# A change to a kernel

A Trainium2 kernel in raw Bass. Each change is traced through the code before it is run; then its result is given, and at the end why.

## The inputs

From the reference program:

~~~python
D_MODEL = 1024
BATCH = 1
SEQ = 128
DEPTH = 2
DEC_BATCH = 1
DEC_SEQ = 512
PAST_LEN = 128
GRID_W = 64
D_CONV = 512
CONV_WIDTH = 31
N_HEADS = 4
HEAD_DIM = 64
V_DIM = 2 * HEAD_DIM
D_QK = N_HEADS * 2 * HEAD_DIM
D_ATTN = N_HEADS * V_DIM
D_MIX = D_CONV + D_ATTN
D_IN = 2 * D_CONV + 2 * D_QK + D_ATTN
N_EXPERTS = 16
EC_FACTOR = 2
D_EXPERT = 1024
ROPE_BASE = 10000.0
ROPE_AXIS = HEAD_DIM // 2
EPS = 1e-6
Q_BLOCK = 128
kernel_name = "hymba_conformer_diffattn_ec_dit_step"
_drawn_inputs = setup_inputs
def setup_inputs(seed: int = 0) -> dict:
    key = jax.random.key(seed)
    ks = jax.random.split(key, 32)
    def nrm(k, shape, scale):
        return jax.random.normal(k, shape, jnp.float32) * scale
    gain = lambda k, shape: 1.0 + nrm(k, shape, 0.01)
    return {
        "x_prompt": nrm(ks[0], (BATCH, SEQ, D_MODEL), 1.0),
        "x_sample": nrm(ks[1], (DEC_BATCH, DEC_SEQ, D_MODEL), 1.0),
        "c": nrm(ks[2], (DEC_BATCH, D_MODEL), 1.0),
        "cache_k": nrm(ks[3], (DEC_BATCH, DEPTH, PAST_LEN, N_HEADS, 2, HEAD_DIM), 1.0),
        "cache_v": nrm(ks[4], (DEC_BATCH, DEPTH, PAST_LEN, N_HEADS, V_DIM), 1.0),
        "c_ctx": nrm(ks[5], (D_MODEL,), 1.0),
        "norm1_g": gain(ks[6], (DEPTH, D_MODEL)),
        "w_mod": nrm(ks[7], (DEPTH, D_MODEL, 6 * D_MODEL), 0.5 * D_MODEL ** -0.5),
        "b_mod": nrm(ks[8], (DEPTH, 6 * D_MODEL), 0.02),
        "w_in": nrm(ks[9], (DEPTH, D_MODEL, D_IN), D_MODEL ** -0.5),
        "conv_w": nrm(ks[10], (DEPTH, CONV_WIDTH, D_CONV), CONV_WIDTH ** -0.5),
        "conv_b": nrm(ks[11], (DEPTH, D_CONV), 0.02),
        "conv_ln_g": gain(ks[12], (DEPTH, D_CONV)),
        "conv_ln_b": nrm(ks[13], (DEPTH, D_CONV), 0.02),
        "lambda_q1": nrm(ks[14], (DEPTH, HEAD_DIM), 0.1),
        "lambda_k1": nrm(ks[15], (DEPTH, HEAD_DIM), 0.1),
        "lambda_q2": nrm(ks[16], (DEPTH, HEAD_DIM), 0.1),
        "lambda_k2": nrm(ks[17], (DEPTH, HEAD_DIM), 0.1),
        "subln_g": gain(ks[18], (DEPTH, V_DIM)),
        "w_out": nrm(ks[19], (DEPTH, D_MIX, D_MODEL), D_MIX ** -0.5),
        "norm2_g": gain(ks[20], (DEPTH, D_MODEL)),
        "w_router": nrm(ks[21], (DEPTH, D_MODEL, N_EXPERTS), D_MODEL ** -0.5),
        "w_gate": nrm(ks[22], (DEPTH, N_EXPERTS, D_MODEL, D_EXPERT), D_MODEL ** -0.5),
        "w_up": nrm(ks[23], (DEPTH, N_EXPERTS, D_MODEL, D_EXPERT), D_MODEL ** -0.5),
        "w_down": nrm(ks[24], (DEPTH, N_EXPERTS, D_EXPERT, D_MODEL), D_EXPERT ** -0.5),
        "final_norm_g": gain(ks[25], (D_MODEL,)),
    }
def setup_inputs(seed=0):
    import zlib
    import numpy as np
    out = dict(_drawn_inputs(seed))
    spreads = {}
    factors = {'norm1_g': 5.74,
     'conv_b': 6.766,
     'conv_ln_g': 8.0,
     'conv_ln_b': 8.0,
     'lambda_k2': 2.717,
     'subln_g': 8.0,
     'norm2_g': 6.4,
     'final_norm_g': 5.554}
    for name, (base, spread) in spreads.items():
        noise = np.random.default_rng([zlib.crc32(name.encode()), seed]).standard_normal(out[name].shape)
        drawn = base * np.exp(spread * noise) if base else spread * noise
        out[name] = __import__('jax').numpy.asarray(drawn.astype(out[name].dtype))
    for name, factor in factors.items():
        out[name] = (out[name] * factor).astype(out[name].dtype)
    return out
~~~

## The kernel

This version passes the check below. Parts that the changes do not touch are left out, as marked.

~~~python
import math
from contextlib import ExitStack
import numpy as np
import concourse.bass as bass
from concourse import mybir
D = 1024
DEPTH = 2
N_CTX, N_LAT, PAST = 128, 512, 128
N_TOK = N_CTX + N_LAT
H, HD = 4, 64
VD = 2 * HD
D_CONV, TAPS = 512, 31
# ... lines 13 to 18 left out
P = 128
KD = D // P
TILES = N_TOK // P
CH = D_CONV // P
HALO = TAPS // 2
U_LEN = HALO + N_CTX + HALO + N_LAT + HALO
C_LEN = N_CTX + HALO + N_LAT
# ... lines 26 to 28 left out
SLOTS = 6
MAP_STEP = BANK + 3 * P
MOD_ORDER = (0, 1, 2, 3, 4, 5, 10, 11, 6, 7, 8, 9)
MOD_FIRST = 4
# ... lines 33 to 40 left out
MOD_SLOTS = ((2, 3), (1, 0))
UNIT_SLOTS = ((2, 3, 4, 5, 1, 0), (1, 0, 4, 5, 3, 2))
OUT_SLOTS = ((1, 0), (3, 2))
MOD_LIST = ([(0, m) for m in MOD_ORDER] + [(1, m) for m in MOD_ORDER[:MOD_FIRST]],
            [(1, m) for m in MOD_ORDER[MOD_FIRST:]])
MOD_EARLY = (MOD_FIRST, 0)
# ... lines 47 to 49 left out
C_BMOD, C_N1, C_N2, C_CB, C_LG, C_LB, C_SUB, C_ALL = 0, 48, 56, 64, 68, 72, 76, 77
class Signal:
    def __init__(self, sem, per_layer, unit=1):
        self.sem, self.per_layer, self.unit = sem, per_layer, unit
    def at(self, layer, n):
        return self.sem, (n + layer * self.per_layer) * self.unit
def build(nc, x_prompt, x_sample, c, cache_k, cache_v, c_ctx, norm1_g, w_mod, b_mod, w_in, conv_w, conv_b,
# ... lines 57 to 61 left out
    AX = mybir.AxisListType.X
    lam_init = [0.8 - 0.6 * math.exp(-0.3 * l) for l in range(DEPTH)]
    ctx = ExitStack()
    with ctx:
        def sb(name, shape, dt=f32):
            return ctx.enter_context(nc.sbuf_tensor(name, shape, dt))
        def signal(name, per_layer=0, unit=1):
            return Signal(ctx.enter_context(nc.semaphore(name)), per_layer, unit)
# ... lines 70 to 72 left out
        free_slots = ring[:, SLOTS - 2:SLOTS, :].rearrange("p s n -> p (s n)")
        mix = sb("mix", [P, KD, N_TOK])
# ... lines 75 to 86 left out
        x_all = qk_flat.rearrange("p (t n) -> p t n", t=TILES)
        mix_flat = mix[:, :, :].rearrange("p k n -> p (k n)")
# ... lines 89 to 92 left out
        conv_tmp = sb("conv_tmp", [P, 2, C_LEN])
# ... lines 94 to 96 left out
        rope_tmp = free_slots[:, o:o + H * N_LAT].rearrange("p (b n) -> p b n", b=H)
        prob = free_slots[:, o:o + 4 * N_TOK].rearrange("p (b c n) -> p b c n", b=2, c=2)
        a_row = free_slots[:, o + 4 * N_TOK:o + 6 * N_TOK].rearrange("p (b n) -> p b n", b=2)
        a_col = free_slots[:, o + 6 * N_TOK:o + 7 * N_TOK]
        conv_rstd = rope_tmp[:, 0:2, :].rearrange("p b n -> p (b n)")[:, 0:C_LEN]
        gate1_cols = free_slots[:, 0:2 * D].rearrange("p (v k n) -> p v k n", v=2, k=KD)
        gate2_cols = free_slots[:, o + 7 * N_TOK:o + 7 * N_TOK + KD * CAP].rearrange("p (k n) -> p k n", k=KD)
        assert o + 7 * N_TOK + KD * CAP <= 2 * UNIT and 2 * D <= o
        o_tok = sb("o_tok", [P, 2, H, VD])
        o_sq = conv_tmp[:, 1, 0:BANK].rearrange("p (h n) -> p h n", h=H)
        cos_sb = sb("cos_sb", [P, N_LAT])
# ... lines 108 to 110 left out
        gate2 = sb("gate2", [CAP, D])
        scale2_x = sb("scale2_x", [P, KD, CAP])
        shift2_x = sb("shift2_x", [P, KD, CAP])
        ident = sb("ident", [P, P])
# ... lines 115 to 123 stand in the diff
        lam_prod = o_tok_flat[:, DEPTH * 4 * HD:DEPTH * 6 * HD].rearrange("p (l f n) -> p l f n", l=DEPTH, f=2)
        cond_silu = sb("cond_silu", [P, KD, STRIP])
        mod_rows = x_tile[:, 0, 0:BANK]
        pair_sum = sb("pair_sum", [P, 2])
        lam_e = sb("lam_e", [P, DEPTH, 2])
# ... lines 129 to 131 left out
        mod = sb("mod", [P, DEPTH, 6 * KD, 2])
        scale1 = sb("scale1", [P, DEPTH, KD, 2])
        scale2 = sb("scale2", [P, KD, 2])
        ssq = sb("ssq", [P, TILES + 1])
        mean_sq = sb("mean_sq", [P, TILES + 1])
        rstd = sb("rstd", [P, TILES + 1])
# ... lines 138 to 149 left out
        pick_space = qk_flat[0:EXPERTS, 4 * D:4 * D + N_TOK + 3 * CAP]
        aff_t = pick_space[:, 0:N_TOK]
        top_v = pick_space[:, N_TOK:N_TOK + CAP]
        top_f = pick_space[:, N_TOK + CAP:N_TOK + 2 * CAP]
        top_i = pick_space[:, N_TOK + 2 * CAP:N_TOK + 3 * CAP].bitcast(u32)
        row_idx = sb("row_idx", [CAP, EXPERTS], u32)
        gsel = sb("gsel", [CAP, EXPERTS])
        ps = ctx.enter_context(nc.psum_tensor("ps", [P, 8, BANK], f32))
        consts_ready = signal("consts_ready")
# ... lines 159 to 175 stand in the diff
        mod_rows_done = signal("mod_rows_done", len(MOD_LIST[0]))
        mod_rows_copied = signal("mod_rows_copied", len(MOD_LIST[0]))
        mod_cols_done = signal("mod_cols_done", len(MOD_LIST[0]))
        mod1_ready = signal("mod1_ready", 1)
        mod2_ready = signal("mod2_ready", 1)
        tile_loaded = [signal(f"tile_loaded{t}", 1, 16) for t in range(TILES)]
        x_loaded = [signal(f"x_loaded{b}", 3 - b, 16) for b in range(2)]
# ... lines 183 to 192 stand in the diff
        glu_ready = signal("glu_ready", CH)
        rope_ready = signal("rope_ready", 2)
        conv_ready = signal("conv_ready", CH)
        keys_transposed = signal("keys_transposed", 1)
# ... lines 197 to 199 left out
        centred = signal("centred", CH)
        squared = signal("squared", CH)
        square_used = signal("square_used", CH)
        conv_std_ready = signal("conv_std_ready", 1)
        conv_normed = signal("conv_normed", CH)
# ... lines 205 to 249 left out
        gain_loaded = signal("gain_loaded", unit=16)
        y_ready = signal("y_ready")
        y_stored = signal("y_stored", unit=16)
        dve_step = signal("dve_step")
        pool_step = signal("pool_step")
        block = ctx.enter_context(nc.Block())
        def halves(bank):
            return ps[:, bank, 0:BLK * CAP].rearrange("p (f n) -> p f n", f=BLK)
        def score_rows(s):
            at = 3 * (s % 2) * BANK
            flat = ps[:, :, :].rearrange("p b n -> p (b n)")
            if s < H:
                return flat[:, at:at + 4 * BANK].rearrange("p (m n) -> p m n", m=2)[:, :, 0:N_CTX]
            return flat[:, at:at + 2 * MAP_STEP].rearrange("p (m n) -> p m n", m=2)[:, :, 0:N_TOK]
        def tokens(t):
            return slice(t * P, (t + 1) * P)
        def vec(t):
            return 0 if t == 0 else 1
# ... lines 268 to 274 stand in the diff
            return slots[:n + 1].count(slots[n])
        def mod_at(l, n):
            u = n - MOD_BLOCK + MOD_EARLY[l]
            return u if n >= MOD_BLOCK and u < len(MOD_LIST[l]) else None
# ... lines 279 to 281 left out
        def _(sp):
            def rows8(w):
                return w.rearrange("(k p) n -> p k n", p=P)
            def proj_unit(l, i):
                sp.dma_start(ring[:, PROJ_SLOTS[l][i % 2], :].rearrange("p (k n) -> p k n", k=KD),
                             rows8(w_in[l])[:, :, PROJ_ORDER[i] * BANK:(PROJ_ORDER[i] + 1) * BANK])\
                  .then_inc(proj_loaded[i % 2].sem, 16)
            def mod_unit(l, u):
                layer, m = MOD_LIST[l][u]
                sp.dma_start(ring[:, mod_slot(l, u), :].rearrange("p (k n) -> p k n", k=KD),
                             rows8(w_mod[layer])[:, :, m * BANK:(m + 1) * BANK])\
                  .then_inc(mod_loaded[mod_slot(l, u)].sem, 16)
            def out_unit(l, half):
                sp.dma_start(ring[:, OUT_SLOTS[l][half], :].rearrange("p (k n) -> p k n", k=KD // 2),
# ... lines 296 to 301 left out
            def expert_unit(l, e, i):
                kk = KD if i < 4 else KD // 2
                sp.dma_start(ring[:, UNIT_SLOTS[l][i], :].rearrange("p (k n) -> p k n", k=kk), expert_src(l, e, i))\
                  .then_inc(expert_loaded[i].sem, 16)
            sp.dma_start(cond_rows[0:KD, :], c_ctx.rearrange("(k p) -> k p", p=P)).then_inc(cond_loaded.sem, 16)
            sp.dma_start(cond_rows[KD:2 * KD, :], c[0].rearrange("(k p) -> k p", p=P)).then_inc(cond_loaded.sem, 16)
            for l in range(DEPTH):
                first, units = MOD_EARLY[l], len(MOD_LIST[l])
# ... lines 310 to 323 stand in the diff
                for i in range(2, 4):
                    sp.wait_ge(*proj_done.at(l, block_no(i - 2, BLK - 1) + 1))
                    proj_unit(l, i)
                for n in range(MOD_BLOCK, BLOCKS):
                    u = mod_at(l, n)
                    if u is not None and u + 2 < units:
                        sp.wait_ge(*mod_rows_done.at(l, u + 1))
                        mod_unit(l, u + 2)
                    if n == 3 * BLK - 1:
                        sp.wait_ge(*proj_done.at(l, n + 1))
                        proj_unit(l, 4)
                    if n == 4 * BLK - 1:
                        sp.wait_ge(*proj_done.at(l, n + 1))
                        out_unit(l, 0)
                sp.wait_ge(*proj_done.at(l, BLOCKS))
                out_unit(l, 1)
                for i in range(6):
                    if i < 2:
                        sp.wait_ge(*mod_rows_done.at(l, units - 1 + i))
                    elif i == 2:
                        sp.wait_ge(*pv_done.at(l, ATT))
                        sp.wait_ge(*gates_transposed.at(l, 2))
                    elif i == 4:
                        sp.wait_ge(*out_lo_used.at(l, 1))
                    elif i == 5:
                        sp.wait_ge(*out_done.at(l, TILES))
                    expert_unit(l, 0, i)
                with sp.Fori(1, EXPERTS) as e:
                    for i in range(6):
                        sp.wait_ge(*expert_used.at(l, e * 6 + (i - 5)))
                        expert_unit(l, e, i)
        @block.tensor
        def _(pe):
# ... lines 357 to 370 stand in the diff
                    for h in range(H):
# ... lines 372 to 377 stand in the diff
                    pe.wait_ge(*mod_rows_copied.at(l, u))
                w = ring[:, mod_slot(l, u), :].rearrange("p (k n) -> p k n", k=KD)
                for k in range(KD):
                    c = k % 4
                    last = nc.tensor.matmul(ps[c * STRIP:(c + 1) * STRIP, 6, :], cond_silu[:, k, :], w[:, k, :],
                                            start=(k < 4), stop=(k >= 4))
                last.then_inc(mod_rows_done.sem, 1)
            def modulation_cols(l, u):
                pe.wait_ge(*mod_rows_copied.at(l, u + 1))
                for b in range(BLK):
                    col = 2 * (u * BLK + b)
                    last = nc.tensor.matmul(ps[:, 7, col:col + 2], mod_rows[:, tokens(b)], pair_sum[:],
                                            start=True, stop=True)
                last.then_inc(mod_cols_done.sem, 1)
            def block_modulation(l, n):
                u = mod_at(l, n - 1)
                if u is not None:
                    modulation_cols(l, u)
                u = mod_at(l, n)
# ... lines 397 to 435 stand in the diff
                    if l == 0:
                        pe.wait_ge(*past_copied.at(0, 1))
                    for c0, c1, bank in ((LAT0, C_LEN, 1), (0, N_CTX, 3)):
                        for j in range(CH):
                            last = nc.tensor.matmul(ps[:, bank, 0:c1 - c0], ones[:], acc[:, j, c0:c1],
                                                    start=(j == 0), stop=(j == CH - 1))
                    last.then_inc(mean_ready.sem, 1)
                def conv_squares():
                    for j in range(CH):
                        pe.wait_ge(*squared.at(l, j + 1))
                        if j == 0:
                            pe.wait_ge(*centred.at(l, CH))
                        for c0, c1, bank in ((LAT0, C_LEN, 5), (0, N_CTX, 3)):
                            last = nc.tensor.matmul(ps[:, bank, 0:c1 - c0], ones[:], conv_tmp[:, j % 2, c0:c1],
                                                    start=(j == 0), stop=(j == CH - 1))
# ... lines 451 to 524 left out
                pe.wait_ge(*centred.at(l, CH))
# ... lines 526 to 575 left out
                def aff_transpose(i):
# ... lines 577 to 579 left out
                    nc.tensor.transpose(ps[0:EXPERTS, 7, 0:P], aff[:], ident[:]).then_inc(aff_transposed.sem, 1)
# ... lines 581 to 634 left out
                def down(e):
                    pe.wait_ge(*result_taken.at(l, e + 1))
                    for half in range(2):
# ... lines 638 to 640 left out
                        for kk in range(KD // 2):
                            k = half * (KD // 2) + kk
                            for n in range(2):
                                last = nc.tensor.matmul(ps[0:CAP, 4 + n, :], hid[:, k, :],
                                                        w[:, kk, n * BANK:(n + 1) * BANK],
# ... lines 646 to 652 left out
        @block.scalar
        def _(act):
            for src, at in ((b_mod, C_BMOD), (norm1_g, C_N1), (norm2_g, C_N2), (conv_b, C_CB),
                            (conv_ln_g, C_LG), (conv_ln_b, C_LB), (subln_g, C_SUB)):
# ... lines 657 to 665 stand in the diff
            def copy_mod_rows(l, u):
                act.wait_ge(*mod_rows_done.at(l, u + 1))
                if l + u > 0:
# ... lines 669 to 695 stand in the diff
                    if i == 0:
                        if b == 0:
                            act.wait_ge(*halo_zero.at(l, 1))
                        nc.scalar.activation(u[:, b, HALO + LAT0:HALO + LAT0 + N_LAT], lat, ACT.Copy)
                        last = nc.scalar.activation(u[:, b, HALO:HALO + N_CTX], con, ACT.Copy)
                    elif i == 1:
                        if b >= 2:
                            act.wait_ge(*glu_ready.at(l, b - 1))
                        nc.scalar.activation(conv_tmp[:, b % 2, LAT0:C_LEN], lat, ACT.Sigmoid)
                        last = nc.scalar.activation(conv_tmp[:, b % 2, 0:N_CTX], con, ACT.Sigmoid)
                    else:
                        dst, scale = (k_t, 1.0) if i == 2 else (q_t, HD ** -0.5)
                        nc.scalar.activation(dst[:, b, N_CTX:N_TOK], lat, ACT.Copy, scale=scale)
                        last = nc.scalar.activation(dst[:, b, 0:N_CTX], con, ACT.Copy, scale=scale)
# ... lines 710 to 715 stand in the diff
                        if j >= 2:
                            act.wait_ge(*square_used.at(l, j - 1))
                        for c0, c1 in ((0, N_CTX), (LAT0, C_LEN)):
                            last = nc.scalar.activation(conv_tmp[:, j % 2, c0:c1], acc[:, j, c0:c1], ACT.Square)
                        last.then_inc(squared.sem, 1)
                def conv_std():
                    act.wait_ge(*square_used.at(l, CH))
                    act.wait_ge(*rope_ready.at(l, 2))
                    for c0, c1, bank in ((LAT0, C_LEN, 5), (0, N_CTX, 3)):
                        last = nc.scalar.activation(conv_rstd[:, c0:c1], ps[:, bank, 0:c1 - c0], ACT.Sqrt,
                                                    scale=1.0 / D_CONV, bias=eps[:])
                    last.then_inc(conv_std_ready.sem, 1)
                for t in range(TILES):
                    n = 4 * BLK + t
                    act.wait_ge(*proj_done.at(l, n + 1))
                    nc.scalar.activation(v_tok[:, t, :], ps[:, 2 * (n % 3), :], ACT.Copy).then_inc(proj_copied.sem, 1)
                    if mod_at(l, n) is not None:
                        copy_mod_rows(l, mod_at(l, n))
# ... lines 734 to 737 left out
                for j in range(CH):
                    act.wait_ge(*conv_normed.at(l, j + 1))
                    for cols, src in ((slice(0, N_CTX), slice(0, N_CTX)), (slice(N_CTX, N_TOK), slice(LAT0, C_LEN))):
                        last = nc.scalar.activation(mix[:, j, cols], acc[:, j, src], ACT.Silu,
                                                    scale=par_cols[:, l, C_LG + j:C_LG + j + 1],
                                                    bias=par_cols[:, l, C_LB + j:C_LB + j + 1])
# ... lines 744 to 748 left out
                act.wait_ge(*glu_ready.at(l, CH))
                nc.scalar.activation(key_rows, ps[:, 6, :], ACT.Copy).then_inc(keys_copied.sem, 1)
# ... lines 751 to 753 left out
                def exps(s):
# ... lines 755 to 757 left out
                    for m in range(2):
                        last = nc.scalar.activation(prob[:, b, m, 0:n], score_rows(s)[:, m, :], ACT.Exp,
                                                    bias=neg_m[:, b, m:m + 1], accum_out=row_sum[:, b, m:m + 1])
                    last.then_inc(probs_ready.sem, 1)
                def mix_o(t):
                    act.wait_ge(*o_transposed.at(l, t + 1))
                    nc.scalar.activation(mix[:, CH:KD, tokens(t)], ps[:, 6, :].rearrange("p (h n) -> p h n", h=H),
                                         ACT.Copy, scale=sub_cols[:, l:l + 1]).then_inc(o_mixed.sem, 1)
# ... lines 766 to 789 left out
                def unit_rows(i):
# ... lines 791 to 794 left out
                    nc.scalar.activation(x_norm[:], x_tile[:, i % 2, :], ACT.Square,
                                         accum_out=ssq[:, TILES:TILES + 1]).then_inc(ssq2_ready.sem, 1)
# ... lines 797 to 800 left out
                    act.dma_start(x_unit[tokens(OUT_TILES[i]), :], x_norm[:]).then_inc(unit_stored.sem, 16)
                def h2_hi(i):
# ... lines 803 to 806 left out
                    for k in range(4, KD):
                        last = nc.scalar.activation(h2_t[:, k, :], ps[:, 5, tokens(k - 4)], ACT.Identity,
                                                    scale=scale2[:, k, v:v + 1], bias=mod[:, l, 3 * KD + k, v:v + 1])
                    last.then_inc(h2_hi_ready.sem, 1)
                def router_exp(i):
                    act.wait_ge(*r_max_ready.at(l, i + 1))
                    nc.scalar.activation(r_exp[:], ps[:, 6, 0:EXPERTS], ACT.Exp, bias=r_max[:],
                                         accum_out=r_sum[:]).then_inc(r_exp_ready.sem, 1)
# ... lines 815 to 830 left out
            for t in range(TILES):
                act.wait_ge(*tile_loaded[t].at(DEPTH, 1))
                last = nc.scalar.activation(mix_flat[:, t * D:(t + 1) * D], x_all[:, t, :], ACT.Square,
                                               accum_out=ssq[:, t:t + 1])
            last.then_inc(ssq_ready.sem, 1)
            for t in range(TILES):
                act.wait_ge(*y_ready.at(0, t + 1))
                dst = y_prompt[0] if t == 0 else y_sample[0, (t - 1) * P:t * P, :]
                act.dma_start(dst, x_all[:, t, :]).then_inc(y_stored.sem, 16)
# ... lines 840 to 842 left out
        def _(dve):
            steps = [0]
            def step(ins):
                ins.then_inc(dve_step.sem, 1)
                steps[0] += 1
                return steps[0]
            def own(n):
# ... lines 850 to 862 stand in the diff
                nc.vector.tensor_reduce(lam_e[:], lam_prod, AX, ALU.add).then_inc(lam_summed.sem, 1)
            def setup_past():
                dve.wait_ge(*past_transposed.at(0, 1))
# ... lines 866 to 869 left out
            def setup_constants():
                dve.wait_ge(*lam_exped.at(0, 1))
                for l in range(DEPTH):
                    nc.vector.tensor_scalar(neg_lam[:, l:l + 1], lam_e[:, l, 1:2], lam_e[:, l, 0:1], -lam_init[l],
                                            ALU.subtract, ALU.add)
                    last = nc.vector.tensor_scalar(sub_cols[:, l:l + 1], par_cols[:, l, C_SUB:C_SUB + 1],
                                                   1.0 - lam_init[l], None, ALU.mult)
                last.then_inc(setup_copied.sem, 1)
            setup_columns()
            for l in range(DEPTH):
                def take_mod(at, layer, units):
                    lo, n = units[0] * BLK, len(units) * BLK
                    bias = par_cols[:, layer, C_BMOD + lo:C_BMOD + lo + n].unsqueeze(2).to_broadcast([P, n, 2])
                    src = ps[:, 7, 2 * at * BLK:2 * (at * BLK + n)].rearrange("p (n v) -> p n v", v=2)
                    return nc.vector.tensor_tensor(mod[:, layer, lo:lo + n, :], src, bias, ALU.add)
                def gain(dst, layer, q, at):
                    g = par_cols[:, layer, at:at + KD].unsqueeze(2).to_broadcast([P, KD, 2])
                    return nc.vector.scalar_tensor_tensor(dst, mod[:, layer, q * KD:(q + 1) * KD, :], 1.0, g,
                                                          ALU.add, ALU.mult)
                dve.wait_ge(*ssq_ready.at(l, 1))
                nc.vector.tensor_scalar(mean_sq[:, 0:TILES], ssq[:, 0:TILES], 1.0 / D, EPS,
# ... lines 891 to 913 stand in the diff
                        dst = u[:, b, ucol:ucol + n]
                        last = nc.vector.tensor_tensor(dst, dst, conv_tmp[:, b % 2, col:col + n], ALU.mult)
                    last.then_inc(glu_ready.sem, 1)
                done = [0] * CH
                def taps(chunks, t0, t1):
                    for t in range(t0, t1):
                        for j in chunks:
                            w = conv_cols[:, l, t * CH + j:t * CH + j + 1]
                            src = u[:, j, t:t + C_LEN]
                            if t == 0:
                                dve.wait_ge(*glu_ready.at(l, j + 1))
                                ins = nc.vector.tensor_scalar(acc[:, j, :], src, w,
                                                              par_cols[:, l, C_CB + j:C_CB + j + 1],
                                                              ALU.mult, ALU.add)
                            else:
                                own(done[j])
                                ins = nc.vector.scalar_tensor_tensor(acc[:, j, :], src, w, acc[:, j, :],
                                                                     ALU.mult, ALU.add)
                            if t == TAPS - 1:
                                ins.then_inc(conv_ready.sem, 1)
                            else:
                                done[j] = step(ins)
                def rotate(i):
                    x = (k_t, q_t)[i][:, :, N_CTX:N_TOK]
# ... lines 938 to 941 left out
                    nc.vector.tensor_tensor(x, x, cos_sb[:].unsqueeze(1).to_broadcast([P, H, N_LAT]), ALU.mult)
                    own(step(nc.vector.tensor_tensor(rope_tmp, rope_tmp,
                                                     sin_sb[:].unsqueeze(1).to_broadcast([P, H, N_LAT]), ALU.mult)))
                    nc.vector.tensor_tensor(x, x, rope_tmp, ALU.add).then_inc(rope_ready.sem, 1)
                glu(0)
                glu(1)
                taps((0, 1), 0, TAPS)
                glu(2)
# ... lines 950 to 955 stand in the diff
                if l == 0:
                    setup_past()
                dve.wait_ge(*mean_ready.at(l, 1))
                for j in range(CH):
                    for c0, c1, bank in ((LAT0, C_LEN, 1), (0, N_CTX, 3)):
                        last = nc.vector.scalar_tensor_tensor(acc[:, j, c0:c1], ps[:, bank, 0:c1 - c0], -1.0 / D_CONV,
                                                              acc[:, j, c0:c1], ALU.mult, ALU.add)
# ... lines 963 to 966 left out
                for c0, c1 in ((0, N_CTX), (LAT0, C_LEN)):
                    last = nc.vector.reciprocal(conv_rstd[:, c0:c1], conv_rstd[:, c0:c1])
                own(step(last))
                for j in range(CH):
                    for c0, c1 in ((0, N_CTX), (LAT0, C_LEN)):
                        last = nc.vector.tensor_tensor(acc[:, j, c0:c1], acc[:, j, c0:c1], conv_rstd[:, c0:c1], ALU.mult)
                    last.then_inc(conv_normed.sem, 1)
                first, units = MOD_EARLY[l], len(MOD_LIST[l])
# ... lines 975 to 978 left out
                if l + 1 < DEPTH:
                    own(step(take_mod(first + 8, l + 1, MOD_ORDER[:MOD_FIRST])))
                    gain(scale1[:, l + 1], l + 1, 1, C_N1).then_inc(mod1_ready.sem, 1)
                own(step(gain(scale2[:], l, 4, C_N2)))
                for dst, q, src in ((shift2_x, 3, mod[:, l]), (scale2_x, 0, scale2)):
                    cols = src[:, q * KD:(q + 1) * KD, :]
# ... lines 985 to 1055 left out
                def mean_square(i):
                    dve.wait_ge(*ssq2_ready.at(l, i + 1))
                    nc.vector.tensor_scalar(mean_sq[:, TILES:TILES + 1], ssq[:, TILES:TILES + 1], 1.0 / D, EPS,
                                            ALU.mult, ALU.add).then_inc(mean_sq2_ready.sem, 1)
# ... lines 1060 to 1072 left out
                def affinity(i):
                    dve.wait_ge(*r_exp_ready.at(l, i + 1))
                    own(step(nc.vector.reciprocal(r_sum[:], r_sum[:])))
                    nc.vector.tensor_scalar(aff[:], r_exp[:], r_sum[:], None, ALU.mult).then_inc(aff_ready.sem, 1)
# ... lines 1077 to 1125 left out
                def modulate_picked(e):
# ... lines 1127 to 1131 left out
                    nc.vector.tensor_tensor(dst, src, sc, ALU.mult).then_inc(picked_scaled.sem, 1)
                    dve.wait_ge(*picked_scaled.at(l, e + 1))
                    nc.vector.tensor_tensor(dst, dst, sh, ALU.add).then_inc(picked_ready.sem, 1)
                def gated_hidden(e):
                    for half in range(2):
                        dve.wait_ge(*expert_used.at(l, e * 6 + (2 * half + 2)))
                        dve.wait_ge(*silu_ready.at(l, e * 2 + half + 1))
                        nc.vector.tensor_tensor(hid[:, half * BLK:(half + 1) * BLK, :],
                                                silu_g[:, half, :].rearrange("p (f n) -> p f n", f=BLK),
                                                halves(2 * half + 1), ALU.mult).then_inc(hid_ready.sem, 1)
# ... lines 1142 to 1153 left out
            dve.wait_ge(*ssq_ready.at(DEPTH, 1))
# ... lines 1155 to 1158 left out
            for t in range(TILES):
                nc.vector.scalar_tensor_tensor(x_all[:, t, :], x_all[:, t, :], rstd[:, t:t + 1], gain_rows,
                                               ALU.mult, ALU.mult).then_inc(y_ready.sem, 1)
        @block.gpsimd
        def _(pool):
            steps = [0]
            def step(ins):
                ins.then_inc(pool_step.sem, 1)
# ... lines 1167 to 1195 left out
            for l in range(DEPTH):
                for t in range(TILES):
                    load_x(x_all[:, t, :], l, t, tile_loaded[t])
                pool.wait_ge(*mean_sq_ready.at(l, 1))
                inv_sqrt(rstd[:, 0:TILES], mean_sq[:, 0:TILES], rstd_ready)
                for at in (0, HALO + N_CTX, U_LEN - HALO):
# ... lines 1202 to 1207 stand in the diff
                pool.wait_ge(*cache_stored.at(l, 2))
                load_x(x_tile[:, 1, :], l, OUT_TILES[1], x_loaded[1])
                def o_inv_sqrt(t):
# ... lines 1211 to 1214 left out
                for i in range(TILES):
                    b = i % 2
                    pool.wait_ge(*x2_ready.at(l, i + 1))
                    pool.dma_start(x_res[tokens(OUT_TILES[i]), :], x_tile[:, b, :])\
                        .then_inc(residual_written[b].sem, 16)
                    pool.wait_ge(*mean_sq2_ready.at(l, i + 1))
                    inv_sqrt(rstd[:, TILES:TILES + 1], mean_sq[:, TILES:TILES + 1], rstd2_ready)
# ... lines 1222 to 1287 left out
~~~

## The check

Each version is built for the chip and then run in the instruction-level simulator with its race detector on. The run must end, and the outputs must be finite and agree with the reference within bounds. A version can fail by a data race, a semaphore race, a deadlock, NaN or inf, wrong values, a read of memory that it has not written, or a refusal by the build. The simulator fills memory that was never written with NaN and refuses most reads of bytes that still belong to an earlier tile.

## Change 1, to the kernel above

~~~diff
--- before.py
+++ after.py
@@ -115,9 +115,11 @@
         ones = sb("ones", [P, P])
         conv_cols = sb("conv_cols", [P, DEPTH, TAPS * CH])
         par_cols = sb("par_cols", [P, DEPTH, C_ALL])
-        cond_rows = free_slots[0:2 * KD, 0:P]
-        conv_rows = free_slots[0:TAPS * CH, P:P + DEPTH * P].rearrange("p (l n) -> p l n", l=DEPTH)
-        par_rows = free_slots[0:C_ALL, 3 * P:3 * P + DEPTH * P].rearrange("p (l n) -> p l n", l=DEPTH)
+        setup_rows = conv_tmp[:, :, :].rearrange("p b n -> p (b n)")
+        cond_rows = setup_rows[0:2 * KD, 0:P]
+        conv_rows = setup_rows[0:TAPS * CH, P:P + DEPTH * P].rearrange("p (l n) -> p l n", l=DEPTH)
+        par_rows = setup_rows[0:C_ALL, 3 * P:3 * P + DEPTH * P].rearrange("p (l n) -> p l n", l=DEPTH)
+        row_scale = setup_rows[:, 5 * P:10 * P].rearrange("p (t n) -> p t n", t=TILES)
         past_k = x_norm[:, 0:DEPTH * BANK].rearrange("p (l n) -> p l n", l=DEPTH)
         o_tok_flat = o_tok[:, :, :, :].rearrange("p b h n -> p (b h n)")
         lam_rows = o_tok_flat[:, 0:DEPTH * 4 * HD].rearrange("p (l f n) -> p l f n", l=DEPTH, f=4)
@@ -159,17 +161,22 @@
         cond_loaded = signal("cond_loaded", unit=16)
         rows_loaded = signal("rows_loaded", unit=16)
         misc_loaded = signal("misc_loaded", unit=16)
-        setup_transposed = signal("setup_transposed")
+        cond_transposed = signal("cond_transposed")
+        par_transposed = signal("par_transposed")
+        conv_rows_loaded = signal("conv_rows_loaded", unit=16)
+        conv_w_transposed = signal("conv_w_transposed")
         setup_copied = signal("setup_copied")
         cond_ready = signal("cond_ready")
         lam_summed = signal("lam_summed")
         lam_exped = signal("lam_exped")
         lam_ready = signal("lam_ready")
         par_ready = signal("par_ready")
+        pair_sum_ready = signal("pair_sum_ready")
+        conv_w_ready = signal("conv_w_ready")
         past_transposed = signal("past_transposed")
         past_copied = signal("past_copied")
         proj_loaded = [signal(f"proj_loaded{b}", 3 - b, 16) for b in range(2)]
-        mod_loaded = [signal(f"mod_loaded{s}", unit=16) for s in range(4)]
+        mod_loaded = [signal(f"mod_loaded{s}", unit=16) for s in range(SLOTS)]
         out_loaded = [signal(f"out_loaded{b}", 1, 16) for b in range(2)]
         expert_loaded = [signal(f"expert_loaded{i}", EXPERTS, 16) for i in range(6)]
         expert_used = signal("expert_used", 6 * EXPERTS)
@@ -183,10 +190,12 @@
         ssq_ready = signal("ssq_ready", 1)
         mean_sq_ready = signal("mean_sq_ready", 1)
         rstd_ready = signal("rstd_ready", 1)
-        x_norm_ready = signal("x_norm_ready", TILES)
+        row_scale_ready = signal("row_scale_ready", TILES)
         x_transposed = signal("x_transposed", TILES)
         h_lo_ready = signal("h_lo_ready", TILES)
         h_hi_ready = signal("h_hi_ready", TILES)
+        first_lo_ready = signal("first_lo_ready")
+        first_hi_ready = signal("first_hi_ready")
         halo_zero = signal("halo_zero", 1)
         proj_done = signal("proj_done", BLOCKS)
         proj_copied = signal("proj_copied", BLOCKS)
@@ -268,7 +277,7 @@
         def block_no(i, b):
             return BLOCK_LIST.index((i, b))
         def mod_slot(l, u):
-            return u if u < MOD_EARLY[l] else MOD_SLOTS[l][u % 2]
+            return 2 + u if u < MOD_EARLY[l] else MOD_SLOTS[l][u % 2]
         def mod_loads(l, u):
             slots = [mod_slot(j, v) for j in range(DEPTH) for v in range(len(MOD_LIST[j]))]
             n = l * len(MOD_LIST[0]) + u
@@ -310,14 +319,12 @@
                 for u in range(first):
                     mod_unit(l, u)
                 for i in range(2):
-                    if l == 0:
-                        sp.wait_ge(*mod_rows_done.at(l, i + 1))
-                    else:
+                    if l > 0:
                         sp.wait_ge(*expert_used.at(l - 1, 6 * (EXPERTS - 1) + i + 1))
                     proj_unit(l, i)
                 for u in range(first, first + 2):
                     if l == 0:
-                        sp.wait_ge(*mod_rows_done.at(l, u - 1))
+                        sp.wait_ge(*mod_rows_done.at(l, u - first + 1))
                     else:
                         sp.wait_ge(*expert_used.at(l - 1, 6 * (EXPERTS - 1) + 5 + u))
                     mod_unit(l, u)
@@ -357,14 +364,20 @@
             pe.wait_ge(*consts_ready.at(0, 2))
             pe.wait_ge(*cond_loaded.at(0, 2))
             nc.tensor.transpose(ps[:, 0, 0:2 * KD], cond_rows, ident[0:2 * KD, 0:2 * KD])\
-              .then_inc(setup_transposed.sem, 1)
-            pe.wait_ge(*rows_loaded.at(0, 8))
-            for l in range(DEPTH):
-                nc.tensor.transpose(ps[:, 7, l * TAPS * CH:(l + 1) * TAPS * CH], conv_rows[:, l, :],
-                                    ident[0:TAPS * CH, 0:TAPS * CH])
-                o = DEPTH * TAPS * CH + l * C_ALL
-                last = nc.tensor.transpose(ps[:, 7, o:o + C_ALL], par_rows[:, l, :], ident[0:C_ALL, 0:C_ALL])
-            last.then_inc(setup_transposed.sem, 1)
+              .then_inc(cond_transposed.sem, 1)
+            def par_transposes():
+                pe.wait_ge(*rows_loaded.at(0, 7))
+                for l in range(DEPTH):
+                    last = nc.tensor.transpose(ps[:, 5, l * C_ALL:(l + 1) * C_ALL], par_rows[:, l, :],
+                                               ident[0:C_ALL, 0:C_ALL])
+                last.then_inc(par_transposed.sem, 1)
+            def conv_w_transposes():
+                pe.wait_ge(*conv_rows_loaded.at(0, 1))
+                pe.wait_ge(*h_lo_ready.at(0, TILES))
+                for l in range(DEPTH):
+                    last = nc.tensor.transpose(ps[:, 4, l * TAPS * CH:(l + 1) * TAPS * CH], conv_rows[:, l, :],
+                                               ident[0:TAPS * CH, 0:TAPS * CH])
+                last.then_inc(conv_w_transposed.sem, 1)
             def past_transposes():
                 pe.wait_ge(*misc_loaded.at(0, 4 * DEPTH + 3 * DEPTH + 2))
                 for l in range(DEPTH):
@@ -372,6 +385,7 @@
                         last = nc.tensor.transpose(ps[:, 1 + 4 * l, tokens(h)], past_k[:, l, tokens(h)], ident[:])
                 last.then_inc(past_transposed.sem, 1)
             pe.wait_ge(*cond_ready.at(0, 1))
+            pe.wait_ge(*pair_sum_ready.at(0, 1))
             def modulation_rows(l, u):
                 pe.wait_ge(mod_loaded[mod_slot(l, u)].sem, 16 * mod_loads(l, u))
                 if l + u > 0:
@@ -397,39 +411,49 @@
                 if u is not None:
                     modulation_rows(l, u)
             def transpose_x(l, t):
-                pe.wait_ge(*x_norm_ready.at(l, t + 1))
+                pe.wait_ge(*row_scale_ready.at(l, t + 1))
                 if t >= 3:
                     pe.wait_ge(*h_lo_ready.at(l, t - 2))
                     pe.wait_ge(*h_hi_ready.at(l, t - 2))
                 for k in range(KD):
-                    last = nc.tensor.transpose(ps[:, 2 * (t % 3) + k // 4, tokens(k % 4)],
-                                               x_all[:, t, tokens(k)], ident[:])
+                    last = nc.tensor.matmul(ps[:, 2 * (t % 3) + k // 4, tokens(k % 4)], x_all[:, t, tokens(k)],
+                                            row_scale[:, t, :], start=True, stop=True)
                 last.then_inc(x_transposed.sem, 1)
             for l in range(DEPTH):
                 if l == 0:
-                    pe.wait_ge(*par_ready.at(0, 1))
-                for u in range(MOD_EARLY[l]):
-                    modulation_rows(l, u)
-                    modulation_cols(l, u)
-                    if u == 1:
-                        for t in range(3):
-                            transpose_x(l, t)
-                for t in range(3 if MOD_EARLY[l] else 0, TILES):
-                    transpose_x(l, t)
-                pe.wait_ge(*h_lo_ready.at(l, TILES))
-                pe.wait_ge(*h_hi_ready.at(l, TILES))
+                    for u in range(MOD_FIRST):
+                        if u == MOD_FIRST - 1:
+                            pe.wait_ge(*par_ready.at(0, 1))
+                            for t in range(TILES):
+                                transpose_x(l, t)
+                        modulation_rows(l, u)
+                        modulation_cols(l, u)
+                        if u == 0:
+                            par_transposes()
+                else:
+                    for t in range(TILES):
+                        transpose_x(l, t)
+                    pe.wait_ge(*h_lo_ready.at(l, TILES))
+                    pe.wait_ge(*h_hi_ready.at(l, TILES))
                 for n, (i, b) in enumerate(BLOCK_LIST):
                     if b == 0:
                         pe.wait_ge(*proj_loaded[i % 2].at(l, i // 2 + 1))
                     w = ring[:, PROJ_SLOTS[l][i % 2], :].rearrange("p (k n) -> p k n", k=KD)
                     if n >= 3:
                         pe.wait_ge(*proj_copied.at(l, n - 2))
+                    if l == 0 and n == 2:
+                        pe.wait_ge(*conv_w_ready.at(0, 1))
                     for bank, cols in ((0, slice(N_CTX, N_TOK)), (1, slice(0, N_CTX))):
-                        for k in range(KD):
+                        for kk in range(KD):
+                            k = kk // 2 + (KD // 2) * (kk % 2)
+                            if l == 0 and n == 0 and bank == 0:
+                                pe.wait_ge(*(first_hi_ready if kk % 2 else first_lo_ready).at(0, kk // 2 + 1))
                             last = nc.tensor.matmul(
                                 ps[:, 2 * (n % 3) + bank, 0:cols.stop - cols.start], w[:, k, tokens(b)],
-                                mix[:, k, cols], start=(k == 0), stop=(k == KD - 1))
+                                mix[:, k, cols], start=(kk == 0), stop=(kk == KD - 1))
                     last.then_inc(proj_done.sem, 1)
+                    if l == 0 and n == 0:
+                        conv_w_transposes()
                     block_modulation(l, n)
                 def conv_means():
                     pe.wait_ge(*conv_ready.at(l, CH))
@@ -657,9 +681,9 @@
                 n = src.shape[1] // P
                 act.dma_start(par_rows[at:at + n, :, :], src.rearrange("l (k p) -> k l p", p=P))\
                    .then_inc(rows_loaded.sem, 16)
-            act.dma_start(conv_rows, conv_w.rearrange("l t (k p) -> (t k) l p", p=P)).then_inc(rows_loaded.sem, 16)
+            act.dma_start(conv_rows, conv_w.rearrange("l t (k p) -> (t k) l p", p=P)).then_inc(conv_rows_loaded.sem, 16)
             act.wait_ge(*consts_ready.at(0, 2))
-            act.wait_ge(*setup_transposed.at(0, 1))
+            act.wait_ge(*cond_transposed.at(0, 1))
             nc.scalar.activation(cond_silu[:, :, 0:2].rearrange("p k v -> p v k"),
                                  ps[:, 0, 0:2 * KD].rearrange("p (v k) -> p v k", v=2), ACT.Silu)\
               .then_inc(cond_ready.sem, 1)
@@ -669,27 +693,51 @@
                     act.wait_ge(*mod_cols_done.at(l, u))
                 nc.scalar.activation(mod_rows, ps[:, 6, :], ACT.Copy).then_inc(mod_rows_copied.sem, 1)
             for l in range(DEPTH):
+                def square(t):
+                    act.wait_ge(*tile_loaded[t].at(l, 1))
+                    ins = nc.scalar.activation(mix_flat[:, t * D:(t + 1) * D], x_all[:, t, :], ACT.Square,
+                                               accum_out=ssq[:, t:t + 1])
+                    if t == TILES - 1:
+                        ins.then_inc(ssq_ready.sem, 1)
                 def h_hi(t):
                     act.wait_ge(*x_transposed.at(l, t + 1))
-                    if t == 0:
-                        act.wait_ge(*mod1_ready.at(l, 1))
                     for k in range(4, KD):
                         last = nc.scalar.activation(mix[:, k, tokens(t)], ps[:, 2 * (t % 3) + 1, tokens(k - 4)],
                                                     ACT.Identity, scale=scale1[:, l, k, vec(t):vec(t) + 1],
                                                     bias=mod[:, l, k, vec(t):vec(t) + 1])
                     last.then_inc(h_hi_ready.sem, 1)
-                for t in range(TILES):
-                    act.wait_ge(*tile_loaded[t].at(l, 1))
-                    last = nc.scalar.activation(mix_flat[:, t * D:(t + 1) * D], x_all[:, t, :], ACT.Square,
-                                               accum_out=ssq[:, t:t + 1])
-                last.then_inc(ssq_ready.sem, 1)
-                for m in range(MOD_EARLY[l]):
-                    copy_mod_rows(l, m)
-                for t in range(TILES):
-                    h_hi(t)
+                def first_hi(t):
+                    act.wait_ge(*x_transposed.at(0, t + 1))
+                    nc.scalar.activation(mix[:, 4:KD, tokens(t)],
+                                         ps[:, 2 * (t % 3) + 1, :].rearrange("p (k n) -> p k n", k=4), ACT.Copy)\
+                      .then_inc(h_hi_ready.sem, 1)
+                def modulate_first_hi(k):
+                    for cols, v in ((slice(N_CTX, N_TOK), 1), (slice(0, N_CTX), 0)):
+                        last = nc.scalar.activation(mix[:, k, cols], mix[:, k, cols], ACT.Identity,
+                                                    scale=scale1[:, 0, k, v:v + 1], bias=mod[:, 0, k, v:v + 1])
+                    last.then_inc(first_hi_ready.sem, 1)
                 if l == 0:
-                    act.wait_ge(*lam_summed.at(0, 1))
-                    nc.scalar.activation(lam_e[:], lam_e[:], ACT.Exp).then_inc(lam_exped.sem, 1)
+                    square(0)
+                    square(1)
+                    copy_mod_rows(0, 0)
+                    square(2)
+                    square(3)
+                    copy_mod_rows(0, 1)
+                    square(4)
+                    copy_mod_rows(0, 2)
+                    for t in range(TILES):
+                        first_hi(t)
+                    copy_mod_rows(0, 3)
+                    act.wait_ge(*mod1_ready.at(0, 1))
+                    act.wait_ge(*h_hi_ready.at(0, TILES))
+                    for k in range(4, KD):
+                        modulate_first_hi(k)
+                else:
+                    for t in range(TILES):
+                        square(t)
+                    act.wait_ge(*mod1_ready.at(l, 1))
+                    for t in range(TILES):
+                        h_hi(t)
                 for n, (i, b) in enumerate(BLOCK_LIST):
                     lat, con = ps[:, 2 * (n % 3), :], ps[:, 2 * (n % 3) + 1, 0:N_CTX]
                     act.wait_ge(*proj_done.at(l, n + 1))
@@ -710,6 +758,9 @@
                     last.then_inc(proj_copied.sem, 1)
                     if mod_at(l, n) is not None:
                         copy_mod_rows(l, mod_at(l, n))
+                if l == 0:
+                    act.wait_ge(*lam_summed.at(0, 1))
+                    nc.scalar.activation(lam_e[:], lam_e[:], ACT.Exp).then_inc(lam_exped.sem, 1)
                 def square_conv():
                     for j in range(CH):
                         act.wait_ge(*centred.at(l, j + 1))
@@ -850,13 +901,17 @@
                 dve.wait_ge(dve_step.sem, n)
             def setup_columns():
                 dve.wait_ge(*consts_ready.at(0, 2))
-                nc.vector.tensor_reduce(pair_sum[:], ident[:].rearrange("p (c n) -> p n c", c=4)[:, 0:2, :], AX, ALU.add)
-                dve.wait_ge(*setup_transposed.at(0, 2))
-                nc.vector.tensor_copy(conv_cols[:].rearrange("p l n -> p (l n)"), ps[:, 7, 0:DEPTH * TAPS * CH])
-                nc.vector.tensor_copy(par_cols[:].rearrange("p l n -> p (l n)"),
-                                      ps[:, 7, DEPTH * TAPS * CH:DEPTH * (TAPS * CH + C_ALL)])\
+                nc.vector.tensor_reduce(pair_sum[:], ident[:].rearrange("p (c n) -> p n c", c=4)[:, 0:2, :], AX, ALU.add)\
+                  .then_inc(pair_sum_ready.sem, 1)
+                dve.wait_ge(*par_transposed.at(0, 1))
+                nc.vector.tensor_copy(par_cols[:].rearrange("p l n -> p (l n)"), ps[:, 5, 0:DEPTH * C_ALL])\
                   .then_inc(par_ready.sem, 1)
                 dve.wait_ge(*par_ready.at(0, 1))
+            def setup_conv_w():
+                dve.wait_ge(*conv_w_transposed.at(0, 1))
+                nc.vector.tensor_copy(conv_cols[:].rearrange("p l n -> p (l n)"), ps[:, 4, 0:DEPTH * TAPS * CH])\
+                  .then_inc(conv_w_ready.sem, 1)
+                dve.wait_ge(*conv_w_ready.at(0, 1))
             def setup_lambda():
                 dve.wait_ge(*misc_loaded.at(0, 4 * DEPTH + 3 * DEPTH + 2))
                 own(step(nc.vector.tensor_tensor(lam_prod, lam_rows[:, :, 0:4:2, :], lam_rows[:, :, 1:4:2, :], ALU.mult)))
@@ -891,23 +946,35 @@
                                         ALU.mult, ALU.add).then_inc(mean_sq_ready.sem, 1)
                 dve.wait_ge(*rstd_ready.at(l, 1))
                 for t in range(TILES):
-                    nc.vector.tensor_scalar(x_all[:, t, :], x_all[:, t, :], rstd[:, t:t + 1], None, ALU.mult)\
-                      .then_inc(x_norm_ready.sem, 1)
+                    nc.vector.tensor_scalar(row_scale[:, t, :], ident[:], rstd[:, t:t + 1], None, ALU.mult)\
+                      .then_inc(row_scale_ready.sem, 1)
                 if l == 0:
+                    for t in range(TILES):
+                        dve.wait_ge(*x_transposed.at(l, t + 1))
+                        nc.vector.tensor_copy(mix[:, 0:4, tokens(t)],
+                                              ps[:, 2 * (t % 3), :].rearrange("p (k n) -> p k n", k=4))\
+                          .then_inc(h_lo_ready.sem, 1)
                     dve.wait_ge(*mod_cols_done.at(0, MOD_FIRST))
                     own(step(take_mod(0, 0, MOD_ORDER[:MOD_FIRST])))
                     gain(scale1[:, 0], 0, 1, C_N1).then_inc(mod1_ready.sem, 1)
-                dve.wait_ge(*mod1_ready.at(l, 1))
-                for t in range(TILES):
-                    dve.wait_ge(*x_transposed.at(l, t + 1))
-                    v = vec(t)
+                    dve.wait_ge(*mod1_ready.at(l, 1))
+                    dve.wait_ge(*h_lo_ready.at(0, TILES))
                     for k in range(4):
-                        last = nc.vector.tensor_scalar(mix[:, k, tokens(t)], ps[:, 2 * (t % 3), tokens(k)],
-                                                       scale1[:, l, k, v:v + 1], mod[:, l, k, v:v + 1],
-                                                       ALU.mult, ALU.add)
-                    last.then_inc(h_lo_ready.sem, 1)
-                if l == 0:
-                    setup_lambda()
+                        for cols, v in ((slice(N_CTX, N_TOK), 1), (slice(0, N_CTX), 0)):
+                            last = nc.vector.tensor_scalar(mix[:, k, cols], mix[:, k, cols], scale1[:, 0, k, v:v + 1],
+                                                           mod[:, 0, k, v:v + 1], ALU.mult, ALU.add)
+                        last.then_inc(first_lo_ready.sem, 1)
+                    setup_conv_w()
+                else:
+                    dve.wait_ge(*mod1_ready.at(l, 1))
+                    for t in range(TILES):
+                        dve.wait_ge(*x_transposed.at(l, t + 1))
+                        v = vec(t)
+                        for k in range(4):
+                            last = nc.vector.tensor_scalar(mix[:, k, tokens(t)], ps[:, 2 * (t % 3), tokens(k)],
+                                                           scale1[:, l, k, v:v + 1], mod[:, l, k, v:v + 1],
+                                                           ALU.mult, ALU.add)
+                        last.then_inc(h_lo_ready.sem, 1)
                 def glu(b):
                     dve.wait_ge(*proj_copied.at(l, block_no(1, b) + 1))
                     for ucol, col, n in ((HALO, 0, N_CTX), (HALO + LAT0, LAT0, N_LAT)):
@@ -950,6 +1017,8 @@
                 glu(3)
                 taps((2, 3), 0, TAPS // 2)
                 rotate(0)
+                if l == 0:
+                    setup_lambda()
                 taps((2, 3), TAPS // 2, TAPS)
                 dve.wait_ge(*rope_ready.at(l, 1))
                 rotate(1)
@@ -1202,6 +1271,7 @@
                     last = nc.gpsimd.memset(u[:, :, at:at + HALO], 0.0)
                 last.then_inc(halo_zero.sem, 1)
                 if l == 0:
+                    pool.wait_ge(*mod1_ready.at(0, 1))
                     load_misc()
                 pool.wait_ge(*mod_cols_done.at(l, len(MOD_LIST[l])))
                 load_x(x_tile[:, 0, :], l, OUT_TILES[0], x_loaded[0])
~~~

### Trace

1. Hunks in order.
   - Setup rows move from `free_slots` (ring slots 4, 5) to `conv_tmp`; new `row_scale` also lives there.
   - `setup_transposed` splits into cond, par and conv_w signals; `pair_sum_ready`, `conv_w_ready`, `row_scale_ready`, `first_lo_ready` and `first_hi_ready` appear; `mod_loaded` grows to 6.
   - `mod_slot` gives 2+u for early units; the SP waits change.
   - PE: par transposes go to bank 5 and conv_w transposes to bank 4; x is transposed by matmul with diag(rstd); the order for l=0 is new, and the k order is interleaved.
   - ACT: squares, row copies and raw copies interleave, followed by in-place modulation; the lambda exp moves later.
   - DVE: diagonal builds, raw copies, modulation, `setup_conv_w`; lambda moves after `rotate(0)`.
   - Pool: a wait on `mod1_ready` before `load_misc`.

2. Size of `conv_tmp`. `C_LEN` = 128+15+512 = 655, so the flat row is 1310 floats. `row_scale` takes 640:1280; rows use 0:128, 128:384, 384:640. These are disjoint and fit. conv_rows has 124 partitions and par_rows 77.

3. Who overwrites `conv_tmp` while it is live? Projection i=1 writes Sigmoid into `conv_tmp[:, b % 2, ...]`, b=0 covering 0:655, which includes conv_rows. That ACT write waits on `proj_done` for its block. PE runs `conv_w_transposes` after block n=0, and later matmuls complete in order after them. If block (1,0) were n=0 the write could precede the transposes, but at n=0 with i=0 the ACT writes `u`. `BLOCK_LIST` is unseen; glu(0) needs (0,0) and (1,0), and `if l == 0 and n == 2` suggests pairs. A block at n≥1 has `proj_done` from matmuls after the transposes. `row_scale` is last read by `transpose_x`, before the projection. These orders hold.

4. `row_scale` at l=1: DVE writes `conv_tmp` 640:1280. Earlier users include `conv_tmp[:,1,0:BANK]` (o_sq) and the conv squares of layer 0. DVE at l=1 is behind `ssq_ready` at l=1, reached through the `tile_loaded` loads of layer 1's x, which depend on layer 0's results. PE reads for conv squares were followed by much signalled work. The o_sq writer and reader lie on omitted lines, yet their results feed x2 before layer 1 loads. Closed by data dependence.

5. `mod_slot` at l=0: early u=0..3 use slots 2,3,4,5; later ones use `MOD_SLOTS[0]` = (2,3). SP loads u 0..3, then proj units 0,1 without waits. `PROJ_SLOTS` is omitted; the first projection previously waited on `mod_rows_done` 1 and 2, when early units 0 and 1 were in slots 0 and 1, so slots 0,1 are consistent. Then u=4 → slot 2 waits `mod_rows_done` ≥ 1, and u=5 → slot 3 waits ≥ 2. Proj units 2,3 reuse 0,1 after `proj_done`. `mod_loads` counts uses of each slot; slots 4,5 count 1. For l=1, u=0,1 use slots (1,0), and `MOD_EARLY[1]` is 0. The counts fit.

6. Do other users of `free_slots` meet slots 4,5 now loaded with early w_mod units? `rope_tmp` is written by DVE in `rotate(0)`, after glu. Units 2,3 are read by PE before projection; `proj_copied` → glu covers it. What about Pool writes into `free_slots` during setup? The constants are on omitted lines; `load_misc` targets past_k in x_norm and lambda rows in o_tok. `mod_rows` is `x_tile[:, 0, 0:BANK]`, unaffected.

7. PSUM. The cond transpose uses bank 0; `cond_ready` gates the rest. Par transposes write bank 5 after unit 0; DVE reads bank 5 and signals `par_ready`; PE waits `par_ready` before `transpose_x`, whose t=2 writes banks 4,5. Ordered. `modulation_rows` uses bank 6: the four strips are written with start for k<4, each strip its own quadrant. Columns go to bank 7, which no longer holds the setup data.

8. Deadlock on PE at l=0. Unit 0: rows, cols (wait copied ≥1; ACT does it after square(0), square(1)). Unit 1 needs copied ≥1, satisfied; ACT copies after squares 2,3. Unit 2 is copied after square(4). At u=3, PE waits `par_ready`, then `transpose_x` needs `row_scale_ready`, from `ssq_ready` at square(4), issued before copy 2. PE's `modulation_cols(0,2)` needs copy 2, which ACT performs. Then t=3 needs `h_lo_ready`≥1 and `h_hi_ready`≥1. DVE copies with only `x_transposed`; ACT first_hi likewise. After them, unit 3 rows → ACT copy 3 → cols → DVE take_mod with `mod_cols_done`≥4. `MOD_FIRST` = 4. No cycle.

9. Does `mix` race? ACT squares write `mix_flat` as scratch, tile t covering floats t·1024..; DVE writes `mix[:, 0:4]`. DVE passes `ssq_ready`, signalled by square(4) only, the final ACT instruction of the in-order queue, as before with `last`. copy_mod_rows sits between but has its own signal. ACT's first_hi writes `mix[:, 4:KD]` over its own square scratch, and x_transposed descends from ssq_ready. Ordered.

10. Modulation in place: ACT waits own `h_hi_ready`≥5, DVE own `h_lo_ready`≥5. scale1 and mod come through `mod1_ready`; DVE waits it as well. PE n=0, bank 0 waits kk=0: lo≥1, kk=1: hi≥1, ..., kk=7: hi≥4. k order is 0,4,1,5,2,6,3,7. Bank 1 follows all eight waits. Both column ranges precede the increment. PSUM bank 0 at n=0 had last been written by t=3 (banks 0,1) and read by copies; first_lo≥1 follows `h_lo_ready`≥5 on DVE. Bank 1's reads precede first_hi. Bank 2,3 (t=1,4), 4,5 (t=2) are equally released.

11. Conv_w transposes write bank 4 after n=0. Readers of bank 4 before: DVE t=2, closed by h_lo_ready ≥5. Next writer: n=2 uses 2·2=4, waiting `conv_w_ready`. DVE reaches `setup_conv_w` after first_lo, before any glu, so no cycle. 248 floats fit. `conv_rows_loaded` unit 16 with one DMA gives 16.

12. `rows_loaded` is now 7 DMAs, 112. The remaining waits of old `rows_loaded` elsewhere cannot be seen, though Pool DMAs do not appear to use it.

13. Layer 1 h_lo/h_hi waits at `at(l, ...)`: layer 0 increments each five, matching TILES. `row_scale_ready` five per layer. `x_transposed` five per layer. `mod1_ready` per_layer 1.

14. x_all is no longer normalised in place. Who reads it later? It aliases qk_flat; k_t and q_t overwrite it at i=2,3 after projection, PE having read it and ACT having squared it. DVE normalised it only for the transpose. The final norm uses its own `rstd`. The matmul x.T @ diag gives the scaled transpose, at fp32, with zeros times finite values elsewhere.

15. Does `load_misc` timing create a hazard? past_k is in x_norm, lambda rows in o_tok. The new Pool wait on `mod1_ready` ≥1 precedes DVE's setup_lambda, now after `rotate(0)`; mod1 does not depend on Pool work behind it. Rstd comes earlier in Pool. cos_sb and sin_sb, read by `rotate(0)`: if `load_misc` loads them, their cover was `setup_lambda`'s `misc_loaded` wait, which stood before glu. Could `rotate(0)` now read them without a wait? The count 4·2+3·2+2 = 16 = lambda 8, past k/v 6 (or part) and 2 more, plausibly cos and sin. The lines 938 to 941 inside `rotate` are left out and may not hold such a wait; the printed diff shows `setup_lambda` placed after `rotate(0)`. On PE, `past_transposes` waits separately.

16. Testing that question further: `rotate(0)` reads `cos_sb` and `sin_sb`. The removed order gave DVE `misc_loaded` before every rotate. Alternatives are `consts_ready`, which counts 2 and covers Pool constants (ident, ones), or a wait inside 938 to 941, which should contain the x slice, the proj_copied waits and two half-rotation copies. With l-dependent setup placed just before it would be natural to place `setup_lambda` before `rotate(0)` if misc covered the tables. Four lines could hold a wait, a loop and swap operations, so the deciding source is undisplayed. The two extra DMAs might equally be c_ctx-like items, but cond has its own signal, and the gain has `gain_loaded`.

17. Lambda exp on ACT now comes after projections and V copies: it waits `lam_summed`, made by DVE after `rotate(0)`. rotate(0) needs K `proj_copied`, done by ACT inside the earlier block loop. If the `if l == 0` stood before the V tiles it would still follow K. The exp waits on nothing from the V-tile projection. `setup_constants` comes later. No cycle. o_tok and lam_rows remain untouched until attention.

18. Weighing. The slot, bank and signal accounts close. The riskiest new access is `rotate(0)` reading `cos_sb` before DVE's `misc_loaded` wait, whose closing line would be among those left out. The conv_rows overwrite by Sigmoid is closed by PE order through `proj_done`. The forecast leans to a pass, with a race as the main alternative.

Verdict before the run: it passes the check (chance of passing: 70 in 100).

### Result

The version failed with a data race.

~~~text
RaceCondition: Single-core race (core 0)
READ(cos_sb) without proper synchronization with prior op WRITE(cos_sb) that updates misc_loaded to 240, but this READ only waited on misc_loaded >= 0. The prior op is SDMA packets on SWDGE queue 0 (qPoolDynamic) engines 0,1,2,3,4,5,6,7,8,9,10,11,12,13,14,15 (#19 on engine 0).
Prior Instruction I-5855 :  PL DMACopy out=[dt.float32@cos_sb_set:[[512, 128], [1, 512]]] in=[dt.float32@in_rope_cos_dram_set:[[512, 128], [1, 512]]] queue=qPoolDynamic mode=Copy oob_is_err=True cce_op=AluOpType.bypass single_packet=False ant_dge_precooked=False  update:S[misc_loaded]+=16
Current Instruction I-4408 : DVE TensorTensor wait:S[dve_step]>=92 out=[dt.float32@qk_set+2688:[[5120, 128], [640, 4], [1, 512]]] in=[dt.float32@qk_set+2688:[[5120, 128], [640, 4], [1, 512]], dt.float32@cos_sb_set:[[512, 128], [0, 4], [1, 512]]] op=AluOpType.mult 
~~~

## Trying a fix

Steps 15 and 16 found it: the unsynchronised `READ(cos_sb)` is the DVE multiply in `rotate(0)`. The `cos_sb` DMA brings `misc_loaded` to 240; the first DVE wait, for 16 * 16 = 256, sits in `setup_lambda()`, which the change placed after `rotate(0)`.

~~~diff
--- before.py
+++ after.py
@@ -1017,7 +1017,7 @@
                 glu(3)
                 taps((2, 3), 0, TAPS // 2)
-                rotate(0)
                 if l == 0:
                     setup_lambda()
+                rotate(0)
                 taps((2, 3), TAPS // 2, TAPS)
                 dve.wait_ge(*rope_ready.at(l, 1))
~~~

The wait for 256 now precedes both rotations on DVE and covers every load counted by `misc_loaded`, including `cos_sb`. Lambda work still follows the first tap half. No cycle appears: `load_misc` needs only `mod1_ready`, which DVE signals earlier, and `lam_summed` merely comes sooner. `rotate(1)` inherits the order. The remaining risk is a second fault that the first hid in the new uses of `conv_tmp` or the ring slots, partly on left-out lines; a pass is more likely. Chance of passing: 84 in 100.

The patched version passed the check.

The run confirms that `setup_lambda()` ahead of `rotate(0)` removes the race and that the order closes no cycle; the patched version was not run on a chip. The patch cures the fault and gives up only the overlap of `rotate(0)` with loads still in flight. "needs only `mod1_ready`" is false: Pool's queue also passes `pool.wait_ge(*mean_sq_ready.at(l, 1))` before `load_misc`. No other printed place needs the same repair.

## Why change 1 failed

The Trainium skill's DMA page says that a DMA's data has landed once its completion semaphore has the full increment. Before change 1, `setup_lambda()` ended the layer 0 normalisation section, ahead of `glu(0)`, so its wait protected every later DVE read of the rope tables. The new Pool wait orders only the start of the loads. A chip has the same missing order and could multiply by stale table data.

The trace in hindsight. Steps 15 and 16 reached the exact read, asking "Could `rotate(0)` now read them without a wait?", and then did not weigh it by what was printed. Step 16 supposed a wait that nothing printed shows, and step 18 forecast a pass with the race as the alternative. The load of `cos_sb` and four lines of `rotate` are not printed, so the code alone did not settle it. The printed facts still favoured the opposite weight: the diff moves the call past `rotate(0)`, and no printed DVE line between its old and new places waits on `misc_loaded`.

Step 16 also expected the x slice among the omitted lines, although `x = (k_t, q_t)[i][:, :, N_CTX:N_TOK]` is printed above them. Its rival idea that `consts_ready` covers the table is refuted by the message, which names `misc_loaded`. Step 15's reading of the six `3 * DEPTH` loads as past k/v was a guess. Step 9 calls `square(4)` the final ACT instruction of the queue; it is only the last of the layer 0 squares, and `copy_mod_rows(0, 2)` follows it, which leaves the order it argued for intact. Step 17 puts the lambda exp after the V copies; the diff puts it ahead of `square_conv` and of the V tile loop, and its finding of no cycle stands, since `rotate(0)` needs only copies made before it. The total of 16 was right, and the passing run of the patched version shows that the wait for it is met and is enough.

To carry over. When a change moves a setup helper that contains a wait, list every later access that relied on the wait, including those to buffers the helper itself never touches, and check that each is still ordered after the event waited for, by this wait or by another.
